# Overlapping the next layer's input norm, transposes and first loads with the end of the expert phase, and storing the final output per tile

A Trainium2 kernel in raw Bass, reviewed for correctness before it was run.

## The reference

~~~python
import math
import jax, jax.numpy as jnp
from jax import lax
import numpy as np
D_MODEL = 1024
BATCH = 1
SEQ = 256
DEPTH = 2
DEC_BATCH = 8
DEC_SEQ = 4
PAST_LEN = 2048
PAGE_SIZE = 128
CHUNK = 128
A_GROUPS = 8
A_GROUP_DIM = 128
D_A = A_GROUPS * A_GROUP_DIM
D_B = D_MODEL
CONV_W = 31
N_MEM = 256
M_HEADS = 4
M_HEAD_DIM = 256
D_M = M_HEADS * M_HEAD_DIM
PEER_HEADS = 8
PEER_KEY_DIM = 128
PEER_HALF = PEER_KEY_DIM // 2
N_KEYS = 128
N_EXPERTS = N_KEYS * N_KEYS
PEER_TOPK = 16
PEER_BLOCK = 256
EPS = 1e-6
SPLITS = [D_A, 2 * D_A, 2 * D_A + D_B, 2 * D_A + 2 * D_B, 2 * D_A + 2 * D_B + D_M,
          2 * D_A + 2 * D_B + D_M + D_MODEL, 2 * D_A + 2 * D_B + D_M + 2 * D_MODEL]
D_IN = 2 * D_A + 2 * D_B + D_M + 3 * D_MODEL
kernel_name = 'hybrid_sgu_conformer_peer_decoder_step'
def _rmsnorm(x, g):
    xf = x.astype(jnp.float32)
    y = xf * lax.rsqrt(jnp.mean(xf * xf, axis=-1, keepdims=True) + EPS)
    return (y * g.astype(jnp.float32)).astype(x.dtype)
def _layernorm(x, g, b):
    xf = x.astype(jnp.float32)
    mu = jnp.mean(xf, axis=-1, keepdims=True)
    var = jnp.mean(jnp.square(xf - mu), axis=-1, keepdims=True)
    y = (xf - mu) * lax.rsqrt(var + EPS)
    return (y * g.astype(jnp.float32) + b.astype(jnp.float32)).astype(x.dtype)
def _spatial_gate(u, v, ws, bs, ln_g, ln_b):
    n, t, _ = u.shape
    L = min(t, CHUNK)
    nc = t // L
    vn = _layernorm(v, ln_g, ln_b)
    vc = vn.reshape(n, nc, L, A_GROUPS, A_GROUP_DIM)
    w = jnp.tril(ws[:, :L, :L])
    s = jnp.einsum('gts,ncsgd->nctgd', w, vc) + bs[:, :L].T[None, None, :, :, None]
    return u * s.reshape(n, t, D_A), vn
def _causal_depthwise(x_ext, w, b):
    y = lax.conv_general_dilated(x_ext, w[:, None, :], (1,), 'VALID',
                                 dimension_numbers=('NWC', 'WIO', 'NWC'),
                                 feature_group_count=x_ext.shape[-1])
    return y + b
def _mem_attend(q, mk, mv):
    n, t, _ = q.shape
    qh = q.reshape(n, t, M_HEADS, M_HEAD_DIM)
    s = jnp.einsum('nthd,nmhd->nhtm', qh, mk).astype(jnp.float32) * (M_HEAD_DIM ** -0.5)
    p = jax.nn.softmax(s, axis=-1).astype(q.dtype)
    o = jnp.einsum('nhtm,nmhd->nthd', p, mv)
    return o.reshape(n, t, D_M)
def _mixing_sublayer(x, mem_k, mem_v, conv_past, w):
    xn = _rmsnorm(x, w['norm_mix_g'])
    h = xn @ w['w_in']
    u_a, v_a, val_b, gate_b, q_m, gl_a, gl_b, gl_m = jnp.split(h, SPLITS, axis=-1)
    y_a, vn = _spatial_gate(jax.nn.gelu(u_a, approximate=False), jax.nn.gelu(v_a, approximate=False),
                            w['a_ws'], w['a_bs'], w['a_ln_g'], w['a_ln_b'])
    glu = val_b * jax.nn.sigmoid(gate_b)
    ext = jnp.concatenate([conv_past, glu], axis=1)
    new_conv = ext[:, -(CONV_W - 1):]
    c = _causal_depthwise(ext, w['b_conv_w'], w['b_conv_b'])
    y_b = jax.nn.silu(_layernorm(c, w['b_ln_g'], w['b_ln_b']))
    y_m = _mem_attend(q_m, mem_k, mem_v)
    merged = (jax.nn.sigmoid(gl_a) * (y_a @ w['w_o_a'])
              + jax.nn.sigmoid(gl_b) * (y_b @ w['w_o_b'])
              + jax.nn.sigmoid(gl_m) * (y_m @ w['w_o_m']))
    return x + merged @ w['w_out'], vn, new_conv
def _peer(xn, wq, keys, u_tab, v_tab):
    n, t, d = xn.shape
    n_tok = n * t
    n_blk = -(-n_tok // PEER_BLOCK)
    pad = n_blk * PEER_BLOCK - n_tok
    xt = jnp.pad(xn.reshape(n_tok, d), ((0, pad), (0, 0))).reshape(n_blk, PEER_BLOCK, d)
    def block(xb):
        q = (xb @ wq).reshape(PEER_BLOCK, PEER_HEADS, 2, PEER_HALF)
        s = jnp.einsum('bhpk,hpnk->bhpn', q, keys)
        v1, i1 = lax.top_k(s[:, :, 0], PEER_TOPK)
        v2, i2 = lax.top_k(s[:, :, 1], PEER_TOPK)
        cand = (v1[..., :, None] + v2[..., None, :]).reshape(PEER_BLOCK, PEER_HEADS, PEER_TOPK * PEER_TOPK)
        cv, ci = lax.top_k(cand, PEER_TOPK)
        e1 = jnp.take_along_axis(i1, ci // PEER_TOPK, axis=-1)
        e2 = jnp.take_along_axis(i2, ci % PEER_TOPK, axis=-1)
        eid = e1 * N_KEYS + e2
        g = jax.nn.softmax(cv.astype(jnp.float32), axis=-1).astype(xb.dtype)
        hid = jax.nn.gelu(jnp.einsum('bd,bhkd->bhk', xb, u_tab[eid]), approximate=False)
        return jnp.einsum('bhk,bhkd->bd', g * hid, v_tab[eid])
    y = lax.map(block, xt)
    return y.reshape(n_blk * PEER_BLOCK, d)[:n_tok].reshape(n, t, d)
def setup_inputs(seed: int = 0) -> dict:
    key = jax.random.key(seed)
    ks = iter(jax.random.split(key, 40))
    f32 = jnp.float32
    def nrm(shape, scale):
        return jax.random.normal(next(ks), shape, f32) * scale
    def gain(shape):
        return 1.0 + 0.05 * jax.random.normal(next(ks), shape, f32)
    return {
        'x_prompt': nrm((BATCH, SEQ, D_MODEL), 1.0),
        'x_sample': nrm((DEC_BATCH, DEC_SEQ, D_MODEL), 1.0),
        'mem_prompt': nrm((BATCH, N_MEM, D_MODEL), 1.0),
        'cache_mem_k': nrm((DEPTH, DEC_BATCH, N_MEM, M_HEADS, M_HEAD_DIM), 1.0),
        'cache_mem_v': nrm((DEPTH, DEC_BATCH, N_MEM, M_HEADS, M_HEAD_DIM), 1.0),
        'state_conv': nrm((DEPTH, DEC_BATCH, CONV_W - 1, D_B), 0.5),
        'norm_mix_g': gain((DEPTH, D_MODEL)),
        'w_in': nrm((DEPTH, D_MODEL, D_IN), D_MODEL ** -0.5),
        'a_ln_g': gain((DEPTH, D_A)),
        'a_ln_b': nrm((DEPTH, D_A), 0.02),
        'a_ws': nrm((DEPTH, A_GROUPS, CHUNK, CHUNK), 0.5 * CHUNK ** -0.5),
        'a_bs': gain((DEPTH, A_GROUPS, CHUNK)),
        'b_conv_w': nrm((DEPTH, CONV_W, D_B), CONV_W ** -0.5),
        'b_conv_b': nrm((DEPTH, D_B), 0.02),
        'b_ln_g': gain((DEPTH, D_B)),
        'b_ln_b': nrm((DEPTH, D_B), 0.02),
        'mem_norm_g': gain((DEPTH, D_MODEL)),
        'w_mem_k': nrm((DEPTH, D_MODEL, D_M), D_MODEL ** -0.5),
        'w_mem_v': nrm((DEPTH, D_MODEL, D_M), D_MODEL ** -0.5),
        'w_o_a': nrm((DEPTH, D_A, D_MODEL), D_A ** -0.5),
        'w_o_b': nrm((DEPTH, D_B, D_MODEL), D_B ** -0.5),
        'w_o_m': nrm((DEPTH, D_M, D_MODEL), D_M ** -0.5),
        'w_out': nrm((DEPTH, D_MODEL, D_MODEL), 0.5 * D_MODEL ** -0.5),
        'norm_ffn_g': gain((DEPTH, D_MODEL)),
        'peer_wq': nrm((DEPTH, D_MODEL, PEER_HEADS * PEER_KEY_DIM), D_MODEL ** -0.5),
        'peer_keys': nrm((DEPTH, PEER_HEADS, 2, N_KEYS, PEER_HALF), PEER_HALF ** -0.5),
        'peer_u': nrm((DEPTH, N_EXPERTS, D_MODEL), D_MODEL ** -0.5),
        'peer_v': nrm((DEPTH, N_EXPERTS, D_MODEL), (PEER_HEADS * PEER_TOPK) ** -0.5),
        'final_norm_g': gain((D_MODEL,)),
    }
def reference(x_prompt, x_sample, mem_prompt, cache_mem_k, cache_mem_v, state_conv,
              norm_mix_g, w_in, a_ln_g, a_ln_b, a_ws, a_bs, b_conv_w, b_conv_b, b_ln_g, b_ln_b,
              mem_norm_g, w_mem_k, w_mem_v, w_o_a, w_o_b, w_o_m, w_out,
              norm_ffn_g, peer_wq, peer_keys, peer_u, peer_v, final_norm_g):
    xp, xs = x_prompt, x_sample
    n_p, n_mem = mem_prompt.shape[0], mem_prompt.shape[1]
    mk_p, mv_p, conv_p, conv_s, chunk_v_s = [], [], [], [], []
    for l in range(DEPTH):
        lw = {'norm_mix_g': norm_mix_g[l], 'w_in': w_in[l], 'a_ln_g': a_ln_g[l], 'a_ln_b': a_ln_b[l],
              'a_ws': a_ws[l], 'a_bs': a_bs[l], 'b_conv_w': b_conv_w[l], 'b_conv_b': b_conv_b[l],
              'b_ln_g': b_ln_g[l], 'b_ln_b': b_ln_b[l], 'w_o_a': w_o_a[l], 'w_o_b': w_o_b[l],
              'w_o_m': w_o_m[l], 'w_out': w_out[l]}
        mem_n = _rmsnorm(mem_prompt, mem_norm_g[l])
        kp = (mem_n @ w_mem_k[l]).reshape(n_p, n_mem, M_HEADS, M_HEAD_DIM)
        vp = (mem_n @ w_mem_v[l]).reshape(n_p, n_mem, M_HEADS, M_HEAD_DIM)
        zero_past = jnp.zeros((xp.shape[0], CONV_W - 1, D_B), xp.dtype)
        xp, _, cp = _mixing_sublayer(xp, kp, vp, zero_past, lw)
        xp = xp + _peer(_rmsnorm(xp, norm_ffn_g[l]), peer_wq[l], peer_keys[l], peer_u[l], peer_v[l])
        xs, vns, cs = _mixing_sublayer(xs, cache_mem_k[l], cache_mem_v[l], state_conv[l], lw)
        xs = xs + _peer(_rmsnorm(xs, norm_ffn_g[l]), peer_wq[l], peer_keys[l], peer_u[l], peer_v[l])
        mk_p.append(kp)
        mv_p.append(vp)
        conv_p.append(cp)
        conv_s.append(cs)
        chunk_v_s.append(vns)
    y_prompt = _rmsnorm(xp, final_norm_g)
    y_sample = _rmsnorm(xs, final_norm_g)
    new_mem_k_prompt = jnp.stack(mk_p)
    new_mem_v_prompt = jnp.stack(mv_p)
    new_conv_prompt = jnp.stack(conv_p)
    new_conv_sample = jnp.stack(conv_s)
    new_chunk_v_sample = jnp.stack(chunk_v_s)
    return (y_prompt, y_sample, new_mem_k_prompt, new_mem_v_prompt, new_conv_prompt, new_conv_sample, new_chunk_v_sample)
_drawn_inputs = setup_inputs
def setup_inputs(seed=0):
    import zlib
    import numpy as np
    out = dict(_drawn_inputs(seed))
    spreads = {}
    factors = {'a_ln_b': 2.787,
     'a_bs': 4.172,
     'b_conv_b': 4.812,
     'b_ln_g': 3.731,
     'b_ln_b': 8.0,
     'norm_ffn_g': 3.812}
    for name, (base, spread) in spreads.items():
        noise = np.random.default_rng([zlib.crc32(name.encode()), seed]).standard_normal(out[name].shape)
        drawn = base * np.exp(spread * noise) if base else spread * noise
        out[name] = __import__('jax').numpy.asarray(drawn.astype(out[name].dtype))
    for name, factor in factors.items():
        out[name] = (out[name] * factor).astype(out[name].dtype)
    return out
~~~

## The kernel before

This version passed the check below.

Parts that the change does not touch are left out, as marked.

~~~python
from contextlib import ExitStack
import numpy as np
import concourse.bass as bass
from concourse import mybir
F32 = mybir.dt.float32
U32 = mybir.dt.uint32
ALU = mybir.AluOpType
ACT = mybir.ActivationFunctionType
AX = mybir.AxisListType
P = 128
DEPTH = 2
D = 1024
KB = D // P
T_P, T_S = 256, 32
T = T_P + T_S
NSEQ, DSEQ = 8, 4
TILES = 3
CONV_W = 31
PAST = CONV_W - 1
M = 256
HEADS, HD = 4, 256
EPS = 1e-6
PH, NK, TOPK = 8, 128, 16
NEXP = NK * NK
STEPS = 2 * PH + 2
GROUPS = 4
NEG = -3.0e38
SCORES = [(0, 0), (1, 0), (0, 1), (1, 1)] + [(h, t) for h in range(2, PH) for t in range(2)] + [(r, 2) for r in range(2)]
WTILES = [("glu", 4), ("mk", 2), ("mv", 2), ("va", 2), ("ua", 2), ("q", 2), ("merge", 12), ("out", 2), ("wq", 2)]
NW = sum(n for _, n in WTILES)
WFIRST = {}
# ... lines 32 to 41 left out
WUSES = [sum(wslot(i) == s for i in range(NW)) for s in range(4)]
PER = dict(
# ... lines 44 to 46 left out
    pe_mk=8, pe_mv=4, kv=12, pe_va=6, va=6, lnv_var=1, ln_norm=3, ln_g=3, ln_done=3,
    pe_ua=8, ua=8, pe_q=8, q=8, pe_sgu=8, ya=8,
    pe_s=4, nm=5, pexp=9, p=5, pe_pt=5, pt=5, pe_o=4, o=5, qz=8, pe_sk=8, pz=8, pe_so=8, osel=4, pe_ot=1,
    pad_zero=1, conv=1, pe_csum=1, cd=1, csq=8, pe_csq=8, cn=1, yb=8,
    merged_zero=1, pe_mg=48, mg=24, mrep=1, pe_out=6, x_updated=6 + 2 * STEPS,
    pe_xt2=5, xnt2=5, pe_wq=PH + 1, pq=2 * PH + 1, qpad_zero=1, pe_sc=STEPS, score=STEPS,
    stage=STEPS, ids=STEPS, cmax=STEPS, gexp=STEPS, xcur=STEPS,
    dots=GROUPS * STEPS, gel=GROUPS * STEPS, diag=GROUPS * STEPS, v_used=GROUPS * STEPS, offset=1,
)
PRIME = dict(x_updated=1, mg=2, dots=GROUPS, v_used=GROUPS, diag=1)
def at(l, name, k):
    return l * PER[name] + (k + PRIME.get(name, 0))
def build(nc, x_in, consts_in, mem_in, cache_in, state_in, w_in, small_in, rows_in, fing_in, ws_in, wss_in, bs_in,
          keys_in, uv_in, y_out, memk_out, memv_out, convp_out, convs_out, vn_out):
    with ExitStack() as ctx:
        def sb(name, shape, dt=F32):
            return ctx.enter_context(nc.sbuf_tensor(name, shape, dt))
        def sem(name):
            return ctx.enter_context(nc.semaphore(name))
        S = {name: sem("s_" + name) for name in PER}
        w_landed = [sem(f"w_landed{i}") for i in range(4)]
        cache_landed = [sem(f"cache_landed{i}") for i in range(3)]
        uv_landed = [sem(f"uv_landed{g}") for g in range(GROUPS)]
        x_landed = [sem(f"x_landed{t}") for t in range(TILES)]
        consts_landed, small_landed, rows_landed = sem("consts_landed"), sem("small_landed"), sem("rows_landed")
        mem_landed, state_landed, ws_landed, bs_landed = sem("mem_landed"), sem("state_landed"), sem("ws_landed"), sem("bs_landed")
        keys_landed, fing_landed = sem("keys_landed"), sem("fing_landed")
        kv_stored, conv_stored, vn_stored, y_stored = sem("kv_stored"), sem("conv_stored"), sem("vn_stored"), sem("y_stored")
        sp_passed, pool_passed, dve_passed, pe_passed = sem("sp_passed"), sem("pool_passed"), sem("dve_passed"), sem("pe_passed")
        arena = sb("arena", [P, 32 * D])
        wbuf = [arena[:, 4096 * s:4096 * (s + 1)].rearrange("p (k c) -> p k c", k=KB) for s in range(4)]
        uvbuf = [arena[:, 2 * D * i:2 * D * (i + 1)] for i in (4, 5, 6, 7, 8, 9, 10, 11, 12, 0, 1, 2, 3, 13, 14, 15)]
        base = [TOPK * D]
        def cut(n):
            base[0] += n
            assert base[0] <= 32 * D
# ... lines 83 to 92 left out
        Y = [y_flat[:, m * KB * T:(m + 1) * KB * T].rearrange("p (c t) -> p c t", c=KB) for m in range(3)]
# ... lines 94 to 124 left out
        gsum, grec, ncmax = cut_small(1), cut_small(1), cut_small(1)
        gate = cut_small(32)
        hid = cut_small(32)
        gel = cut_small(32)
        kv_region = sb("kv", [P, 4 * D])
        kT = kv_region[:, 0:KB * M].rearrange("p (c t) -> p c t", c=KB)
        vmem = kv_region[:, KB * M:].rearrange("p (m d) -> p m d", m=2)
        keys = kv_region[:, 0:PH * M].rearrange("p (h n) -> p h n", h=PH)
        ffn_g = kv_region[:, 2 * D:3 * D]
        xcur = ffn_g
        diag = kv_region[:, 3 * D:4 * D].rearrange("p (i c) -> p i c", i=8)
        c_region = sb("cache", [P, 3 * 2 * D])
        cache = [c_region[:, 2 * D * i:2 * D * (i + 1)] for i in range(3)]
        scores = c_region[:, 0:STEPS * 256]
        stg = c_region[:, STEPS * 256:(STEPS + 1) * 256]
        cand = c_region[:, (STEPS + 1) * 256:(STEPS + 2) * 256]
        rest = c_region[:, (STEPS + 2) * 256:(STEPS + 3) * 256]
        onehot = c_region[:, (STEPS + 3) * 256:(STEPS + 5) * 256]
        consts = sb("consts", [P, 3 * P + P + 16])
        ident = consts[:, 0:P]
        ones = consts[:, 3 * P:4 * P]
# ... lines 146 to 154 left out
        eoff = stat[:, 38:39]
        idx_u = sb("idx_u", [P, 112], U32)
        ids = idx_u[:, 0:32]
        top_i = idx_u[:, 32:64]
        cand_i = idx_u[:, 64:80]
        ab_u = idx_u[:, 80:112]
        bank = [ctx.enter_context(nc.psum_tensor(f"bank{i}", [P, 512], F32)) for i in range(8)]
        block = ctx.enter_context(nc.Block())
        XT = [(0, 0, 4, 0), (0, 4, 4, 1), (1, 0, 4, 2), (1, 4, 4, 3), (2, 0, 8, 0)]
        TOK = [(0, 128), (128, 128), (256, 32)]
        def qz_cols(b, n):
            v = qz_flat[b].rearrange("p (h x) -> p h x", h=HEADS)[:, :, 0:256]
            return v.rearrange("p h (d c) -> p h d c", d=2)[:, :, :, 4 * n:4 * n + 4]
        def pz_cols(ap, n):
            return ap.rearrange("p (b c) -> p b c", b=8)[:, :, 4 * n:4 * n + 4]
        @block.sync
        def _(sp):
            for t in range(TILES):
                sp.dma_start(x[:, t], x_in[:, t]).then_inc(x_landed[t], 16)
            sp.dma_start(consts[:, :], consts_in).then_inc(consts_landed, 16)
            with sp.Fori(0, DEPTH) as l:
                def rows(ap, per, off, n=P):
                    return ap[bass.ds(l * per + off, n), :]
                def load_w(i):
                    sp.dma_start(arena[:, 4096 * wslot(i):4096 * (wslot(i) + 1)],
                                 rows(w_in, NW * P, i * P)).then_inc(w_landed[wslot(i)], 16)
                def load_cache(i):
                    sp.dma_start(cache[i % 3], rows(cache_in, 16 * P, i * P)).then_inc(cache_landed[i % 3], 16)
                sp.wait_ge(S["x_updated"], at(l, "x_updated", 0))
                sp.dma_start(small[:, :], rows(small_in, P, 0)).then_inc(small_landed, 16)
                load_w(0)
                sp.dma_start(vn_region[:, 0:KB * M], mem_in).then_inc(mem_landed, 16)
                load_w(1)
                sp.dma_start(ext_s_flat, rows(state_in, P, 0)).then_inc(state_landed, 16)
                load_w(2)
                load_w(3)
                sp.wait_ge(S["pe_xt"], at(l, "pe_xt", 5))
                sp.dma_start(xn_region[:, 0:2 * D], rows(rows_in, P, 0)[:, 0:2 * D]).then_inc(rows_landed, 16)
                sp.dma_start(wsT, rows(ws_in, P, 0).rearrange("p (g t) -> p g t", g=KB)).then_inc(ws_landed, 16)
                sp.dma_start(wsS[0:T_S], rows(wss_in, T_S, 0, T_S).rearrange("p (g t) -> p g t", g=KB)).then_inc(ws_landed, 16)
                for i in range(3):
# ... lines 196 to 212 left out
                sp.wait_ge(S["kv"], at(l, "kv", 12))
                sp.dma_start(rows(memk_out, P, 0), kv_region[:, 0:2 * D]).then_inc(kv_stored, 16)
                sp.dma_start(rows(memv_out, P, 0), kv_region[:, 2 * D:4 * D]).then_inc(kv_stored, 16)
                for i in range(14, 18):
                    load_next(i)
# ... lines 218 to 221 left out
                sp.wait_ge(S["ln_done"], at(l, "ln_done", 3))
                sp.dma_start(rows(vn_out, T_S, 0, T_S), vn[0:T_S, 2, :]).then_inc(vn_stored, 16)
                for i in range(18, NW):
                    load_next(i)
                sp.wait_ge(S["o"], at(l, "o", 5))
                sp.sem_inc(sp_passed, 1)
                sp.wait_ge(kv_stored, l * 32 + 32)
                sp.dma_start(kv_region[:, 0:2 * D], rows(keys_in, P, 0)).then_inc(keys_landed, 16)
                sp.dma_start(ffn_g, rows(rows_in, P, 0)[:, 2 * D:3 * D]).then_inc(keys_landed, 16)
            sp.wait_ge(S["x_updated"], DEPTH * PER["x_updated"] + 1)
            sp.dma_start(ffn_g, fing_in).then_inc(fing_landed, 16)
            sp.wait_ge(S["xrows"], DEPTH * PER["xrows"] + 3)
            sp.dma_start(y_out, xn_region[:, :]).then_inc(y_stored, 16)
            sp.wait_ge(kv_stored, DEPTH * 32)
            sp.wait_ge(conv_stored, DEPTH * 32)
            sp.wait_ge(vn_stored, DEPTH * 16)
            sp.wait_ge(y_stored, 16)
        @block.gpsimd
        def _(pool):
            with pool.Fori(0, DEPTH) as l:
                pool.wait_ge(S["x_updated"], at(l, "x_updated", 0))
                pool.sem_inc(pool_passed, 1)
                nc.gpsimd.memset(ext_p[:, :, 0:PAST], 0.0).then_inc(S["past_zero"], 1)
                pool.wait_ge(ws_landed, l * 32 + 32)
                pool.sem_inc(pool_passed, 1)
                nc.gpsimd.affine_select(out=wsT, in_=wsT, compare_op=ALU.is_ge, fill=0.0, base=0,
# ... lines 248 to 273 left out
                pool.wait_ge(S["ln_done"], at(l, "ln_done", 3))
                pool.dma_start(xn_region[0:1, 0:KB * 160], bs_in[bass.ds(l, 1), :]).then_inc(bs_landed, 16)
                pool.wait_ge(S["pt"], at(l, "pt", 5))
                pool.sem_inc(pool_passed, 1)
# ... lines 278 to 289 left out
                def gathers(s, q):
                    for g in range(GROUPS):
                        pool.wait_ge(S["ids"], at(l, "ids", s + 1))
                        pool.wait_ge(S["v_used"], at(l, "v_used", GROUPS * (s - 1) + g + 1))
                        if g == 0:
                            pool.wait_ge(S["pe_out"], at(l, "pe_out", 6))
# ... lines 296 to 309 left out
        def _(act):
            def A(out, in_, func, name, bias=0.0, scale=1.0, accum=None):
                ins = nc.scalar.activation(out, in_, func, bias=bias, scale=scale, **({} if accum is None else {"accum_out": accum}))
                return ins.then_inc(S[name], 1)
            act.wait_ge(consts_landed, 16)
            def row_squares(l, t, updated):
                act.wait_ge(x_landed[t], 16)
                act.wait_ge(S["x_updated"], at(l, "x_updated", updated))
                A(xn[:, t], x[:, t], ACT.Square, "squares", accum=ssq[:, t:t + 1])
            def row_root(l, t, done):
                act.wait_ge(S["meansq"], at(l, "meansq", done + t + 1))
                A(rt[:, t:t + 1], msq[:, t:t + 1], ACT.Sqrt, "roots")
            def norm_rows(l):
                for t in range(TILES):
                    row_squares(l, t, 0)
                for t in range(TILES):
                    row_root(l, t, 0)
            def root(l, out, in_):
                A(out, in_, ACT.Sqrt, "roots")
            with act.Fori(0, DEPTH) as l:
                norm_rows(l)
                for c in range(KB):
                    act.wait_ge(S["pe_glu"], at(l, "pe_glu", 2 * c + 1))
                    if c >= 2:
                        act.wait_ge(S["glu"], at(l, "glu", 2 * (c - 1)))
                    A(sg[:, c % 2], bank[2 * (c % 2)][:, 0:T], ACT.Sigmoid, "sig")
                    if c == 0:
                        act.wait_ge(mem_landed, l * 16 + 16)
                        A(kT, memT, ACT.Square, "memsq")
                    if c == 2:
# ... lines 340 to 395 left out
                with act.Fori(0, 3) as m:
                    for c in range(KB):
                        act.wait_ge(S["pe_mg"], at(l, "pe_mg", m * 16 + 2 * c + 1))
                        act.wait_ge(S["mg"], at(l, "mg", m * 8 + c - 1))
                        A(sg[:, c % 2], bank[2 * (c % 2)][:, 0:T], ACT.Sigmoid, "sig")
                def turned(*parts):
                    for i in parts:
                        t, k0, nk, b = XT[i]
                        a, n = TOK[t]
                        act.wait_ge(S["pe_xt2"], at(l, "pe_xt2", i + 1))
                        A(xnT[:, k0:k0 + nk, a:a + n], bank[b][:, 0:nk * n].rearrange("p (k t) -> p k t", k=nk), ACT.Copy, "xnt2")
                def stage(s):
                    act.wait_ge(S["ids"], at(l, "ids", s))
                    A(stg, scores[:, bass.ds(s * 256, 256)] if not isinstance(s, int) else scores[:, 256 * s:256 * (s + 1)], ACT.Copy, "stage")
                def gate_exp(s):
                    act.wait_ge(S["cmax"], at(l, "cmax", s + 1))
                    A(gexp, cand_v, ACT.Exp, "gexp", bias=ncmax, accum=gsum)
                def step(s, q, last, begun=False):
                    if not last and not begun:
                        stage(s + 1)
# ... lines 416 to 419 left out
                def gelu(s, q, g):
                    act.wait_ge(S["dots"], at(l, "dots", GROUPS * s + g + 1))
                    a = 16 * q + 4 * g
                    A(gel[:, a:a + 4], hid[:, a:a + 4], ACT.Gelu, "gel")
                def tile_of(j):
                    act.wait_ge(S["dots"], at(l, "dots", j * 8))
                    t = j // 4
                    A(xcur, xn_region[:, bass.ds(t * D, D)] if not isinstance(t, int) else xn[:, t], ACT.Copy, "xcur")
                    act.wait_ge(S["diag"], at(l, "diag", j * 8))
                    A(selcur, consts[:, bass.ds(t * P, P)] if not isinstance(t, int) else consts[:, P * t:P * (t + 1)], ACT.Copy, "xcur")
                def score(i):
                    h, t = SCORES[i]
                    s = PH * t + h
                    act.wait_ge(S["pe_sc"], at(l, "pe_sc", i + 1))
                    A(scores[:, 256 * s:256 * (s + 1)], bank[6 + i % 2 if i else 3][:, 0:256], ACT.Copy, "score")
                row_squares(l, 0, 2)
# ... lines 436 to 468 left out
                step(0, 0, False, begun=True)
                step(1, 1, False)
                tile_of(1)
                with act.Fori(1, STEPS // 2 - 1) as j:
                    step(j * 2, 0, False)
                    step(j * 2 + 1, 1, False)
                    tile_of(j + 1)
                step(STEPS - 2, 0, False)
                step(STEPS - 1, 1, True)
            norm_rows(DEPTH)
        @block.vector
        def _(dve):
            V = nc.vector
            for name in ("x_updated", "mg", "dots", "diag"):
                dve.sem_inc(S[name], PRIME[name])
            V.memset(eoff, 0.0)
            dve.wait_ge(consts_landed, 16)
            for t in range(TILES):
                dve.wait_ge(x_landed[t], 16)
            def inv_norm(l, k, roots_before):
                for t in range(TILES):
                    dve.wait_ge(S["squares"], at(l, "squares", k + t + 1))
                    V.tensor_scalar(msq[:, t:t + 1], ssq[:, t:t + 1], 1.0 / D, EPS, ALU.mult, ALU.add).then_inc(S["meansq"], 1)
                for t in range(TILES):
                    dve.wait_ge(S["roots"], at(l, "roots", roots_before + t + 1))
                    V.reciprocal(rstd[:, t:t + 1], rt[:, t:t + 1]).then_inc(S["rstd"], 1)
                    dve.drain()
                    yield t
            def one_over_root(l, k):
                dve.wait_ge(S["roots"], at(l, "roots", k))
                V.reciprocal(rstd, rt).then_inc(S["rstd"], 1)
                dve.drain()
            with dve.Fori(0, DEPTH) as l:
                for t in inv_norm(l, 0, 0):
                    V.tensor_scalar(xn[:, t], x[:, t], rstd[:, t:t + 1], None, ALU.mult).then_inc(S["xrows"], 1)
                dve.wait_ge(small_landed, l * 16 + 16)
                for i, (t, k0, nk, b) in enumerate(XT):
                    a, n = TOK[t]
                    dve.wait_ge(S["pe_xt"], at(l, "pe_xt", i + 1))
                    V.tensor_tensor(xnT[:, k0:k0 + nk, a:a + n], bank[b][:, 0:nk * n].rearrange("p (k t) -> p k t", k=nk),
                                    g_mix[:, k0:k0 + nk].unsqueeze(2).to_broadcast([P, nk, n]), ALU.mult).then_inc(S["xnt"], 1)
                def memory_sum():
                    dve.wait_ge(S["pe_memsq"], at(l, "pe_memsq", 1))
                    V.tensor_scalar(rb[:, 0:M], bank[4][:, 0:M], 1.0 / D, EPS, ALU.mult, ALU.add).then_inc(S["varsum"], 1)
                def memory_norm():
                    dve.wait_ge(S["roots"], at(l, "roots", 4))
                    V.reciprocal(rb[:, 0:M], rb[:, 0:M]).then_inc(S["rstd"], 1)
                    dve.drain()
                    for k in range(KB):
                        V.scalar_tensor_tensor(out=memT[:, k], in0=memT[:, k], scalar=g_mem[:, k:k + 1], in1=rb[:, 0:M],
# ... lines 519 to 561 left out
                for t, n in enumerate((P, P, T_S)):
                    V.tensor_scalar(vn[0:n, t], vn[0:n, t], mv[0:n, t, 0:1], rstd[0:n, t:t + 1], ALU.subtract, ALU.mult).then_inc(S["ln_norm"], 1)
                def att_max(h):
                    dve.wait_ge(S["pe_s"], at(l, "pe_s", h + 1))
                    V.tensor_reduce(rmax, bank[4 + h % 2][:, :].rearrange("p (t m) -> p t m", t=2), AX.X, ALU.max)
                    dve.drain()
                    V.tensor_scalar(nmax, rmax, -HD ** -0.5, None, ALU.mult).then_inc(S["nm"], 1)
                def att_norm(h):
                    dve.wait_ge(S["pexp"], at(l, "pexp", 2 * h + 2))
                    V.reciprocal(rinv, rsum)
                    dve.drain()
                    pr = prob.rearrange("p (t m) -> p t m", t=2)
                    V.tensor_tensor(pr, pr, rinv.unsqueeze(2).to_broadcast([P, 2, M]), ALU.mult).then_inc(S["p"], 1)
                att_max(0)
                att_norm(0)
# ... lines 577 to 586 left out
                att_norm(3)
                dve.wait_ge(S["roots"], at(l, "roots", 6))
                V.reciprocal(rb, rb).then_inc(S["rstd"], 1)
                dve.drain()
                V.tensor_tensor(yB, yB, rb.unsqueeze(1).to_broadcast([P, KB, T]), ALU.mult).then_inc(S["cn"], 1)
                dve.wait_ge(S["pe_sk"], at(l, "pe_sk", 8))
                V.tensor_reduce(rmax[:, 0:1], bank[3][:, 0:256], AX.X, ALU.max)
                dve.drain()
                V.tensor_scalar(nmax[:, 0:1], rmax[:, 0:1], -HD ** -0.5, None, ALU.mult).then_inc(S["nm"], 1)
                dve.wait_ge(S["pexp"], at(l, "pexp", 9))
                V.reciprocal(rinv[:, 0:1], rsum[:, 0:1])
                dve.drain()
                V.tensor_scalar(prob[:, 256:512], prob[:, 256:512], rinv[:, 0:1], None, ALU.mult).then_inc(S["p"], 1)
                for g in range(KB):
                    dve.wait_ge(S["pe_sgu"], at(l, "pe_sgu", g + 1))
# ... lines 602 to 604 left out
                with dve.Fori(0, 3) as m:
                    for c in range(KB):
# ... lines 607 to 609 left out
                        dve.drain()
                        V.tensor_tensor(merged[:, c, 0:T], merged[:, c, 0:T], sg[:, c % 2], ALU.add).then_inc(S["mg"], 1)
                dve.drain()
                src = merged[:, :, T_P:T].unsqueeze(2).to_broadcast([P, KB, 3, T_S])
                V.tensor_copy(merged[:, :, T:384].rearrange("p c (j t) -> p c j t", j=3), src).then_inc(S["mrep"], 1)
                def add_out(t):
                    for r in (2 * t, 2 * t + 1):
                        dve.wait_ge(S["pe_out"], at(l, "pe_out", r + 1))
                        xs = x[:, t, 512 * (r % 2):512 * (r % 2 + 1)]
                        V.tensor_tensor(xs, xs, bank[4 + r % 4][:, :], ALU.add).then_inc(S["x_updated"], 1)
                def ffn_norm(t):
                    dve.wait_ge(S["squares"], at(l, "squares", 3 + t + 1))
                    V.tensor_scalar(msq[:, t:t + 1], ssq[:, t:t + 1], 1.0 / D, EPS, ALU.mult, ALU.add).then_inc(S["meansq"], 1)
                    dve.wait_ge(S["roots"], at(l, "roots", 6 + t + 1))
                    V.reciprocal(rstd[:, t:t + 1], rt[:, t:t + 1]).then_inc(S["rstd"], 1)
                    dve.drain()
                    V.scalar_tensor_tensor(out=xn[:, t], in0=x[:, t], scalar=rstd[:, t:t + 1], in1=ffn_g,
                                           op0=ALU.mult, op1=ALU.mult).then_inc(S["xrows"], 1)
                def top16(vals, idx, src, scratch):
                    V.max(vals[:, 0:8], src)
# ... lines 630 to 648 left out
                def pick_experts(q):
                    top16(cand_v, cand_i, cand, rest)
                    dve.drain()
                    V.tensor_scalar(ncmax, cand_v[:, 0:1], -1.0, None, ALU.mult).then_inc(S["cmax"], 1)
                    V.tensor_scalar(ab_u[:, 0:16], cand_i, 4, None, ALU.logical_shift_right)
                    V.tensor_scalar(ab_u[:, 16:32], cand_i, 15, None, ALU.bitwise_and)
# ... lines 655 to 668 left out
                    dve.drain()
                    V.tensor_scalar(ids[:, 16 * q:16 * q + 16], eid_f, eoff, None, ALU.add).then_inc(S["ids"], 1)
                def diags(s, q, g):
                    dve.wait_ge(S["gel"], at(l, "gel", GROUPS * s + g + 1))
                    dve.wait_ge(S["v_used"], at(l, "v_used", GROUPS * s + g - 1))
                    for i in range(4):
                        a = 16 * q + 4 * g + i
                        ins = V.tensor_scalar(diag[:, 4 * (g % 2) + i], selcur, gel[:, a:a + 1], gate[:, a:a + 1], ALU.mult, ALU.mult)
                    ins.then_inc(S["diag"], 1)
                def gates(s, q):
                    dve.wait_ge(S["gexp"], at(l, "gexp", s + 1))
# ... lines 680 to 682 left out
                    dve.drain()
                def dots(s, q, g):
                    dve.wait_ge(uv_landed[g], l * (64 * STEPS) + (s * 64 + 64))
                    for i in range(4 * g, 4 * g + 4):
                        ins = V.tensor_tensor_reduce(out=uvbuf[i][:, 0:D], in0=uvbuf[i][:, 0:D], in1=xcur, scale=1.0, scalar=0.0,
                                                     op0=ALU.mult, op1=ALU.add, accum_out=hid[:, 16 * q + i:16 * q + i + 1])
                    ins.then_inc(S["dots"], 1)
                def add_share(s, q, tile):
                    dve.wait_ge(S["v_used"], at(l, "v_used", GROUPS * s + GROUPS))
                    for n in range(2):
                        if isinstance(tile, int):
                            xs = x[:, tile, 512 * n:512 * (n + 1)]
                        else:
                            xs = x[:, :, :].rearrange("p t d -> p (t d)")[:, bass.ds(tile * D + 512 * n, 512)]
                        V.tensor_tensor(xs, xs, bank[2 * q + n][:, :], ALU.add).then_inc(S["x_updated"], 1)
                    dve.drain()
                def step(s, q, last, before=None):
                    dots(s, q, 0)
                    if not last:
# ... lines 702 to 711 left out
                    dots(s, q, 3)
                    if not last:
                        gates(s + 1, 1 - q)
                    diags(s, q, 3)
                def pair(j, last):
                    s = j * 2
                    tile = j // 4
                    dve.wait_ge(S["xcur"], at(l, "xcur", j * 2 + 2))
                    step(s, 0, False)
                    step(s + 1, 1, last, (s, 0, tile))
                    add_share(s + 1, 1, tile)
                add_out(0)
                dve.wait_ge(keys_landed, l * 32 + 32)
                ffn_norm(0)
                add_out(1)
                pick_halves(0)
                pick_experts(0)
                ffn_norm(1)
                add_out(2)
                ffn_norm(2)
                gates(0, 0)
                with dve.Fori(0, STEPS // 2 - 1) as j:
                    pair(j, False)
                pair(STEPS // 2 - 1, True)
                V.tensor_scalar(eoff, eoff, float(NEXP), None, ALU.add).then_inc(S["offset"], 1)
                dve.drain()
            dve.wait_ge(fing_landed, 16)
            for t in inv_norm(DEPTH, 0, 0):
                V.scalar_tensor_tensor(out=xn[:, t], in0=x[:, t], scalar=rstd[:, t:t + 1], in1=ffn_g,
                                       op0=ALU.mult, op1=ALU.mult).then_inc(S["xrows"], 1)
        @block.tensor
        def _(pe):
            MM = nc.tensor.matmul
            pe.sem_inc(S["v_used"], PRIME["v_used"])
            pe.wait_ge(consts_landed, 16)
            with pe.Fori(0, DEPTH) as l:
                def tile_in(i):
                    pe.wait_ge(w_landed[wslot(i)], l * (16 * WUSES[wslot(i)]) + 16 * (wuse(i) + 1))
                    return wbuf[wslot(i)]
                def down(out, w, b, rhs):
                    for k in range(KB):
                        ins = MM(out, w[:, k, P * b:P * (b + 1)], rhs[:, k], start=k == 0, stop=k == KB - 1)
                    return ins
                def transposes(rows_before, name, parts):
                    for i in parts:
                        t, k0, nk, b = XT[i]
                        n = TOK[t][1]
                        pe.wait_ge(S["xrows"], at(l, "xrows", rows_before + t + 1))
                        if i == 4:
                            out_of = "xnt" if name == "pe_xt" else "xnt2"
                            pe.wait_ge(S[out_of], at(l, out_of, 1))
                            pe.sem_inc(pe_passed, 1)
                        for k in range(nk):
                            ins = nc.tensor.transpose(bank[b][:, n * k:n * (k + 1)], xn[0:n, t, P * (k0 + k):P * (k0 + k + 1)], ident[0:n, 0:n])
                        ins.then_inc(S[name], 1)
                pe.wait_ge(S["x_updated"], at(l, "x_updated", 0))
                transposes(0, "pe_xt", range(5))
                pe.wait_ge(S["xnt"], at(l, "xnt", 5))
                for c in range(KB):
                    if c % 2 == 0:
                        w = tile_in(WFIRST["glu"] + c // 2)
                    if c >= 2:
                        pe.wait_ge(S["glu"], at(l, "glu", 2 * (c - 1)))
                    for v in range(2):
                        down(bank[2 * (c % 2) + v][:, 0:T], w, 2 * (c % 2) + v, xnT).then_inc(S["pe_glu"], 1)
                    if c == 1:
                        pe.wait_ge(S["memsq"], at(l, "memsq", 1))
# ... lines 779 to 808 left out
                for b in range(KB):
# ... lines 810 to 813 left out
                    else:
                        pe.wait_ge(S["ua"], at(l, "ua", b - 3))
                    down(bank[b % 4][:, 0:T], w, b % 4, xnT).then_inc(S["pe_ua"], 1)
                for b in range(KB):
                    if b % 4 == 0:
# ... lines 819 to 821 left out
                    else:
                        pe.wait_ge(S["q"], at(l, "q", b - 3))
                    down(bank[4 + b % 4][:, 0:T], w, b % 4, xnT).then_inc(S["pe_q"], 1)
                pe.wait_ge(S["q"], at(l, "q", 8))
                def att_scores(h):
# ... lines 827 to 851 left out
                def sample_scores(n):
                    pe.wait_ge(S["qz"], at(l, "qz", n + 1))
                    pe.wait_ge(cache_landed[n % 3], l * (16 * (6 if n % 3 == 0 else 5)) + 16 * (n // 3 + 1))
                    kc = cache[n % 3].rearrange("p (c t) -> p c t", c=KB)
                    for c in range(KB):
# ... lines 857 to 910 left out
                for n in range(NSEQ):
                    i = 8 + n
                    pe.wait_ge(S["pz"], at(l, "pz", n + 1))
                    pe.wait_ge(cache_landed[i % 3], l * (16 * (6 if i % 3 == 0 else 5)) + 16 * (i // 3 + 1))
                    vc = cache[i % 3].rearrange("p (m d) -> p m d", m=2)
                    for m in range(2):
# ... lines 917 to 929 left out
                with pe.Fori(0, 3) as m:
                    for c in range(KB):
                        i = WFIRST["merge"] + c // 2
                        if c % 2 == 0:
                            s = wslot(i)
                            pe.wait_ge(w_landed[s], l * (16 * WUSES[s]) + (m * 16 + 16 * (wuse(i) + 1)))
                        pe.wait_ge(S["mg"], at(l, "mg", m * 8 + c - 1))
                        if c == 2:
                            pe.wait_ge(S["o"], at(l, "o", 5))
# ... lines 939 to 947 left out
                        ins.then_inc(S["pe_mg"], 1)
                pe.wait_ge(S["mg"], at(l, "mg", 24))
                w = [tile_in(WFIRST["out"] + i) for i in range(2)]
                def project(r):
                    if r == 4:
                        pe.wait_ge(S["mrep"], at(l, "mrep", 1))
                    if r >= 4:
                        pe.wait_ge(S["x_updated"], at(l, "x_updated", r - 3))
                    for k in range(KB):
                        ins = MM(bank[4 + r % 4][:, :], merged[:, k, P * (r // 2):P * (r // 2 + 1)], w[r % 2][:, k, :], start=k == 0, stop=k == KB - 1)
# ... lines 958 to 963 left out
                def score(i):
# ... lines 965 to 967 left out
                        pe.wait_ge(S["score"], at(l, "score", i - 1))
                    if t < 2:
                        MM(out, pqT[:, h, P * t:P * (t + 1)], keys[:, h], start=True, stop=True).then_inc(S["pe_sc"], 1)
                    else:
                        for j in range(4):
                            ins = MM(out, qpad[:, 2 * j + h], keys[:, 2 * j + h], start=j == 0, stop=j == 3)
                        ins.then_inc(S["pe_sc"], 1)
                for r in range(3):
                    project(r)
                transposes(3, "pe_xt2", (0, 1))
                project(3)
                pe.wait_ge(S["xnt2"], at(l, "xnt2", 2))
                query(0, bank[2][:, 0:P], 0, P)
                pe.wait_ge(keys_landed, l * 32 + 32)
                pe.wait_ge(S["pq"], at(l, "pq", 1))
                score(0)
                project(4)
                project(5)
                pe.wait_ge(S["score"], at(l, "score", 1))
                transposes(3, "pe_xt2", (2, 3, 4))
                pe.wait_ge(S["xnt2"], at(l, "xnt2", 5))
                pe.wait_ge(S["x_updated"], at(l, "x_updated", 6))
                for h in range(PH):
                    if h >= 2:
                        pe.wait_ge(S["pq"], at(l, "pq", 2 * (h - 1) + 1))
                    a = P if h == 0 else 0
                    query(h, bank[4 + h % 2][:, a:T], a, T)
                    if h == 2:
                        pe.wait_ge(S["pq"], at(l, "pq", 5))
# ... lines 997 to 1000 left out
                with pe.Fori(0, STEPS // 2) as j:
                    for q in range(2):
                        s = j * 2 + q
                        pe.wait_ge(S["x_updated"], at(l, "x_updated", s * 2 + 4))
                        for g in range(GROUPS):
                            pe.wait_ge(S["diag"], at(l, "diag", GROUPS * s + g + 1))
                            pe.wait_ge(uv_landed[g], l * (64 * STEPS) + (s * 64 + 64))
                            for i in range(4):
                                for n in range(2):
                                    ins = MM(bank[2 * q + n][:, :], diag[:, 4 * (g % 2) + i], uvbuf[4 * g + i][:, D + 512 * n:D + 512 * (n + 1)],
                                             start=g == 0 and i == 0, stop=g == GROUPS - 1 and i == 3)
                            ins.then_inc(S["v_used"], 1)
def kernel(**inputs):
    import concourse.bacc as bacc
    from concourse.bass_utils import run_bass_kernel_spmd
    I = {k: np.asarray(v) for k, v in inputs.items()}
    L = DEPTH
# ... lines 1018 to 1024 left out
    sel[:, 2] = np.tile(np.eye(T_S), (4, 4))
    consts = np.concatenate([sel.reshape(P, -1), np.ones((P, P)), np.tile(np.arange(16), (P, 1))], axis=1).astype(np.float32)
# ... lines 1027 to 1058 left out
    bs = np.concatenate([I["a_bs"], np.tile(I["a_bs"][:, :, :DSEQ], (1, 1, NSEQ))], axis=2)
# ... lines 1060 to 1076 left out
    args = {k: nc.dram_tensor(k, a.shape, mybir.dt.from_np(a.dtype), kind="ExternalInput").ap() for k, a in arrays.items()}
    args.update({k: nc.dram_tensor(k, s, F32, kind="ExternalOutput").ap() for k, s in outs.items()})
# ... lines 1079 to 1090 left out
~~~

## The change

The change removes the idle stretch between layers. Tiles 0 and 1 are final once the last pair of expert steps begins, so their RMS norm runs there, and their transposes follow into banks that the last step does not use. The small parameters and first weight tile load before the last group finishes, and only tile 2 is normed at the top of a layer. At the end, the final gain lands in the dead key region, and each tile of y is stored as soon as it is scaled.

~~~diff
--- before.py
+++ after.py
@@ -52,9 +52,9 @@
     pe_xt2=5, xnt2=5, pe_wq=PH + 1, pq=2 * PH + 1, qpad_zero=1, pe_sc=STEPS, score=STEPS,
     stage=STEPS, ids=STEPS, cmax=STEPS, gexp=STEPS, xcur=STEPS,
     dots=GROUPS * STEPS, gel=GROUPS * STEPS, diag=GROUPS * STEPS, v_used=GROUPS * STEPS, offset=1,
 )
-PRIME = dict(x_updated=1, mg=2, dots=GROUPS, v_used=GROUPS, diag=1)
+PRIME = dict(x_updated=5, mg=2, dots=GROUPS, v_used=GROUPS, diag=1)
 def at(l, name, k):
     return l * PER[name] + (k + PRIME.get(name, 0))
 def build(nc, x_in, consts_in, mem_in, cache_in, state_in, w_in, small_in, rows_in, fing_in, ws_in, wss_in, bs_in,
           keys_in, uv_in, y_out, memk_out, memv_out, convp_out, convs_out, vn_out):
@@ -69,9 +69,9 @@
         uv_landed = [sem(f"uv_landed{g}") for g in range(GROUPS)]
         x_landed = [sem(f"x_landed{t}") for t in range(TILES)]
         consts_landed, small_landed, rows_landed = sem("consts_landed"), sem("small_landed"), sem("rows_landed")
         mem_landed, state_landed, ws_landed, bs_landed = sem("mem_landed"), sem("state_landed"), sem("ws_landed"), sem("bs_landed")
-        keys_landed, fing_landed = sem("keys_landed"), sem("fing_landed")
+        keys_landed, fing_landed, y_rows = sem("keys_landed"), sem("fing_landed"), sem("y_rows")
         kv_stored, conv_stored, vn_stored, y_stored = sem("kv_stored"), sem("conv_stored"), sem("vn_stored"), sem("y_stored")
         sp_passed, pool_passed, dve_passed, pe_passed = sem("sp_passed"), sem("pool_passed"), sem("dve_passed"), sem("pe_passed")
         arena = sb("arena", [P, 32 * D])
         wbuf = [arena[:, 4096 * s:4096 * (s + 1)].rearrange("p (k c) -> p k c", k=KB) for s in range(4)]
@@ -130,8 +130,9 @@
         kT = kv_region[:, 0:KB * M].rearrange("p (c t) -> p c t", c=KB)
         vmem = kv_region[:, KB * M:].rearrange("p (m d) -> p m d", m=2)
         keys = kv_region[:, 0:PH * M].rearrange("p (h n) -> p h n", h=PH)
         ffn_g = kv_region[:, 2 * D:3 * D]
+        fing = kv_region[:, 0:D]
         xcur = ffn_g
         diag = kv_region[:, 3 * D:4 * D].rearrange("p (i c) -> p i c", i=8)
         c_region = sb("cache", [P, 3 * 2 * D])
         cache = [c_region[:, 2 * D * i:2 * D * (i + 1)] for i in range(3)]
@@ -160,30 +161,34 @@
         ab_u = idx_u[:, 80:112]
         bank = [ctx.enter_context(nc.psum_tensor(f"bank{i}", [P, 512], F32)) for i in range(8)]
         block = ctx.enter_context(nc.Block())
         XT = [(0, 0, 4, 0), (0, 4, 4, 1), (1, 0, 4, 2), (1, 4, 4, 3), (2, 0, 8, 0)]
+        XT_BANK = (0, 1, 4, 5, 6)
+        XT2_BANK = [b for _, _, _, b in XT]
         TOK = [(0, 128), (128, 128), (256, 32)]
         def qz_cols(b, n):
             v = qz_flat[b].rearrange("p (h x) -> p h x", h=HEADS)[:, :, 0:256]
             return v.rearrange("p h (d c) -> p h d c", d=2)[:, :, :, 4 * n:4 * n + 4]
         def pz_cols(ap, n):
             return ap.rearrange("p (b c) -> p b c", b=8)[:, :, 4 * n:4 * n + 4]
         @block.sync
         def _(sp):
-            for t in range(TILES):
+            sp.dma_start(x[:, 0], x_in[:, 0]).then_inc(x_landed[0], 16)
+            sp.dma_start(consts[:, :], consts_in).then_inc(consts_landed, 16)
+            for t in range(1, TILES):
                 sp.dma_start(x[:, t], x_in[:, t]).then_inc(x_landed[t], 16)
-            sp.dma_start(consts[:, :], consts_in).then_inc(consts_landed, 16)
             with sp.Fori(0, DEPTH) as l:
                 def rows(ap, per, off, n=P):
                     return ap[bass.ds(l * per + off, n), :]
                 def load_w(i):
                     sp.dma_start(arena[:, 4096 * wslot(i):4096 * (wslot(i) + 1)],
                                  rows(w_in, NW * P, i * P)).then_inc(w_landed[wslot(i)], 16)
                 def load_cache(i):
                     sp.dma_start(cache[i % 3], rows(cache_in, 16 * P, i * P)).then_inc(cache_landed[i % 3], 16)
-                sp.wait_ge(S["x_updated"], at(l, "x_updated", 0))
+                sp.wait_ge(S["v_used"], at(l, "v_used", -1))
                 sp.dma_start(small[:, :], rows(small_in, P, 0)).then_inc(small_landed, 16)
                 load_w(0)
+                sp.wait_ge(S["x_updated"], at(l, "x_updated", 0))
                 sp.dma_start(vn_region[:, 0:KB * M], mem_in).then_inc(mem_landed, 16)
                 load_w(1)
                 sp.dma_start(ext_s_flat, rows(state_in, P, 0)).then_inc(state_landed, 16)
                 load_w(2)
@@ -227,16 +232,17 @@
                 sp.sem_inc(sp_passed, 1)
                 sp.wait_ge(kv_stored, l * 32 + 32)
                 sp.dma_start(kv_region[:, 0:2 * D], rows(keys_in, P, 0)).then_inc(keys_landed, 16)
                 sp.dma_start(ffn_g, rows(rows_in, P, 0)[:, 2 * D:3 * D]).then_inc(keys_landed, 16)
-            sp.wait_ge(S["x_updated"], DEPTH * PER["x_updated"] + 1)
-            sp.dma_start(ffn_g, fing_in).then_inc(fing_landed, 16)
-            sp.wait_ge(S["xrows"], DEPTH * PER["xrows"] + 3)
-            sp.dma_start(y_out, xn_region[:, :]).then_inc(y_stored, 16)
+            sp.wait_ge(S["pe_sc"], DEPTH * PER["pe_sc"])
+            sp.dma_start(fing, fing_in).then_inc(fing_landed, 16)
+            for t in range(TILES):
+                sp.wait_ge(y_rows, t + 1)
+                sp.dma_start(y_out[:, D * t:D * (t + 1)], xn[:, t]).then_inc(y_stored, 16)
             sp.wait_ge(kv_stored, DEPTH * 32)
             sp.wait_ge(conv_stored, DEPTH * 32)
             sp.wait_ge(vn_stored, DEPTH * 16)
-            sp.wait_ge(y_stored, 16)
+            sp.wait_ge(y_stored, 16 * TILES)
         @block.gpsimd
         def _(pool):
             with pool.Fori(0, DEPTH) as l:
                 pool.wait_ge(S["x_updated"], at(l, "x_updated", 0))
@@ -318,17 +324,17 @@
                 A(xn[:, t], x[:, t], ACT.Square, "squares", accum=ssq[:, t:t + 1])
             def row_root(l, t, done):
                 act.wait_ge(S["meansq"], at(l, "meansq", done + t + 1))
                 A(rt[:, t:t + 1], msq[:, t:t + 1], ACT.Sqrt, "roots")
-            def norm_rows(l):
-                for t in range(TILES):
-                    row_squares(l, t, 0)
-                for t in range(TILES):
+            def norm_rows(l, tiles, updated):
+                for t in tiles:
+                    row_squares(l, t, updated)
                     row_root(l, t, 0)
             def root(l, out, in_):
                 A(out, in_, ACT.Sqrt, "roots")
+            norm_rows(0, (0, 1), 0)
             with act.Fori(0, DEPTH) as l:
-                norm_rows(l)
+                norm_rows(l, (2,), 0)
                 for c in range(KB):
                     act.wait_ge(S["pe_glu"], at(l, "pe_glu", 2 * c + 1))
                     if c >= 2:
                         act.wait_ge(S["glu"], at(l, "glu", 2 * (c - 1)))
@@ -474,9 +480,10 @@
                     step(j * 2 + 1, 1, False)
                     tile_of(j + 1)
                 step(STEPS - 2, 0, False)
                 step(STEPS - 1, 1, True)
-            norm_rows(DEPTH)
+                norm_rows(l + 1, (0, 1), -4)
+            norm_rows(DEPTH, (2,), 0)
         @block.vector
         def _(dve):
             V = nc.vector
             for name in ("x_updated", "mg", "dots", "diag"):
@@ -484,30 +491,33 @@
             V.memset(eoff, 0.0)
             dve.wait_ge(consts_landed, 16)
             for t in range(TILES):
                 dve.wait_ge(x_landed[t], 16)
-            def inv_norm(l, k, roots_before):
-                for t in range(TILES):
-                    dve.wait_ge(S["squares"], at(l, "squares", k + t + 1))
+            def mix_norm(l, tiles):
+                for t in tiles:
+                    dve.wait_ge(S["squares"], at(l, "squares", t + 1))
                     V.tensor_scalar(msq[:, t:t + 1], ssq[:, t:t + 1], 1.0 / D, EPS, ALU.mult, ALU.add).then_inc(S["meansq"], 1)
-                for t in range(TILES):
-                    dve.wait_ge(S["roots"], at(l, "roots", roots_before + t + 1))
+                    dve.wait_ge(S["roots"], at(l, "roots", t + 1))
                     V.reciprocal(rstd[:, t:t + 1], rt[:, t:t + 1]).then_inc(S["rstd"], 1)
                     dve.drain()
-                    yield t
+                    V.tensor_scalar(xn[:, t], x[:, t], rstd[:, t:t + 1], None, ALU.mult).then_inc(S["xrows"], 1)
             def one_over_root(l, k):
                 dve.wait_ge(S["roots"], at(l, "roots", k))
                 V.reciprocal(rstd, rt).then_inc(S["rstd"], 1)
                 dve.drain()
+            mix_norm(0, (0, 1))
             with dve.Fori(0, DEPTH) as l:
-                for t in inv_norm(l, 0, 0):
-                    V.tensor_scalar(xn[:, t], x[:, t], rstd[:, t:t + 1], None, ALU.mult).then_inc(S["xrows"], 1)
                 dve.wait_ge(small_landed, l * 16 + 16)
-                for i, (t, k0, nk, b) in enumerate(XT):
-                    a, n = TOK[t]
-                    dve.wait_ge(S["pe_xt"], at(l, "pe_xt", i + 1))
-                    V.tensor_tensor(xnT[:, k0:k0 + nk, a:a + n], bank[b][:, 0:nk * n].rearrange("p (k t) -> p k t", k=nk),
-                                    g_mix[:, k0:k0 + nk].unsqueeze(2).to_broadcast([P, nk, n]), ALU.mult).then_inc(S["xnt"], 1)
+                def turned(*parts):
+                    for i in parts:
+                        t, k0, nk, _ = XT[i]
+                        a, n = TOK[t]
+                        dve.wait_ge(S["pe_xt"], at(l, "pe_xt", i + 1))
+                        V.tensor_tensor(xnT[:, k0:k0 + nk, a:a + n], bank[XT_BANK[i]][:, 0:nk * n].rearrange("p (k t) -> p k t", k=nk),
+                                        g_mix[:, k0:k0 + nk].unsqueeze(2).to_broadcast([P, nk, n]), ALU.mult).then_inc(S["xnt"], 1)
+                turned(0, 1)
+                mix_norm(l, (2,))
+                turned(2, 3, 4)
                 def memory_sum():
                     dve.wait_ge(S["pe_memsq"], at(l, "pe_memsq", 1))
                     V.tensor_scalar(rb[:, 0:M], bank[4][:, 0:M], 1.0 / D, EPS, ALU.mult, ALU.add).then_inc(S["varsum"], 1)
                 def memory_norm():
@@ -718,8 +728,10 @@
                     tile = j // 4
                     dve.wait_ge(S["xcur"], at(l, "xcur", j * 2 + 2))
                     step(s, 0, False)
                     step(s + 1, 1, last, (s, 0, tile))
+                    if last:
+                        mix_norm(l + 1, (0, 1))
                     add_share(s + 1, 1, tile)
                 add_out(0)
                 dve.wait_ge(keys_landed, l * 32 + 32)
                 ffn_norm(0)
@@ -734,12 +746,13 @@
                     pair(j, False)
                 pair(STEPS // 2 - 1, True)
                 V.tensor_scalar(eoff, eoff, float(NEXP), None, ALU.add).then_inc(S["offset"], 1)
                 dve.drain()
+            mix_norm(DEPTH, (2,))
             dve.wait_ge(fing_landed, 16)
-            for t in inv_norm(DEPTH, 0, 0):
-                V.scalar_tensor_tensor(out=xn[:, t], in0=x[:, t], scalar=rstd[:, t:t + 1], in1=ffn_g,
-                                       op0=ALU.mult, op1=ALU.mult).then_inc(S["xrows"], 1)
+            dve.drain()
+            for t in range(TILES):
+                V.tensor_tensor(xn[:, t], xn[:, t], fing, ALU.mult).then_inc(y_rows, 1)
         @block.tensor
         def _(pe):
             MM = nc.tensor.matmul
             pe.sem_inc(S["v_used"], PRIME["v_used"])
@@ -751,22 +764,23 @@
                 def down(out, w, b, rhs):
                     for k in range(KB):
                         ins = MM(out, w[:, k, P * b:P * (b + 1)], rhs[:, k], start=k == 0, stop=k == KB - 1)
                     return ins
-                def transposes(rows_before, name, parts):
+                def transposes(rows_before, name, parts, banks):
                     for i in parts:
-                        t, k0, nk, b = XT[i]
+                        t, k0, nk, _ = XT[i]
                         n = TOK[t][1]
                         pe.wait_ge(S["xrows"], at(l, "xrows", rows_before + t + 1))
                         if i == 4:
-                            out_of = "xnt" if name == "pe_xt" else "xnt2"
-                            pe.wait_ge(S[out_of], at(l, out_of, 1))
+                            if rows_before:
+                                pe.wait_ge(S["xnt2"], at(l, "xnt2", 1))
                             pe.sem_inc(pe_passed, 1)
                         for k in range(nk):
-                            ins = nc.tensor.transpose(bank[b][:, n * k:n * (k + 1)], xn[0:n, t, P * (k0 + k):P * (k0 + k + 1)], ident[0:n, 0:n])
+                            ins = nc.tensor.transpose(bank[banks[i]][:, n * k:n * (k + 1)], xn[0:n, t, P * (k0 + k):P * (k0 + k + 1)],
+                                                      ident[0:n, 0:n])
                         ins.then_inc(S[name], 1)
-                pe.wait_ge(S["x_updated"], at(l, "x_updated", 0))
-                transposes(0, "pe_xt", range(5))
+                pe.wait_ge(S["x_updated"], at(l, "x_updated", -2))
+                transposes(0, "pe_xt", range(5), XT_BANK)
                 pe.wait_ge(S["xnt"], at(l, "xnt", 5))
                 for c in range(KB):
                     if c % 2 == 0:
                         w = tile_in(WFIRST["glu"] + c // 2)
@@ -973,9 +987,9 @@
                             ins = MM(out, qpad[:, 2 * j + h], keys[:, 2 * j + h], start=j == 0, stop=j == 3)
                         ins.then_inc(S["pe_sc"], 1)
                 for r in range(3):
                     project(r)
-                transposes(3, "pe_xt2", (0, 1))
+                transposes(3, "pe_xt2", (0, 1), XT2_BANK)
                 project(3)
                 pe.wait_ge(S["xnt2"], at(l, "xnt2", 2))
                 query(0, bank[2][:, 0:P], 0, P)
                 pe.wait_ge(keys_landed, l * 32 + 32)
@@ -983,9 +997,9 @@
                 score(0)
                 project(4)
                 project(5)
                 pe.wait_ge(S["score"], at(l, "score", 1))
-                transposes(3, "pe_xt2", (2, 3, 4))
+                transposes(3, "pe_xt2", (2, 3, 4), XT2_BANK)
                 pe.wait_ge(S["xnt2"], at(l, "xnt2", 5))
                 pe.wait_ge(S["x_updated"], at(l, "x_updated", 6))
                 for h in range(PH):
                     if h >= 2:
~~~

## The check

The check is the build for the chip, then a run in the instruction-level simulator with its race detector on. The run must end, and the outputs must be finite and agree with the reference within bounds. The ways it can end:

A. it passes
B. a data race: two accesses to the same memory (SBUF, PSUM or DRAM) that nothing orders, a PSUM bank conflict among them
C. a semaphore race: a wait that different increments can meet, or an increment or clear that is not ordered with a wait and can change what the wait sees
D. deadlock or hang: instructions wait on each other for ever, whether the build finds the cycle, the simulator stops, or the run times out
E. NaN or inf turns up in an output or on the way
F. wrong values: finite, but they differ from the reference by more than the check allows
G. a read of memory that was never written or still holds another tile's data, or an access out of bounds
H. the build refuses the kernel: no space, an operand or instruction that the hardware rules do not allow, or a check of the builder such as low-precision accumulation
I. the chip stops the program with an error

## The review, before the run

**x_updated counts.** Each layer adds 6 + 2·18 = 42, and the prime is now 5.
- ACT's `norm_rows(l + 1, (0, 1), -4)` waits at l=0 for 42+1 = 43. That is 5+6+32, the value after the share of s=15. `tile = j // 4` sends s=16 and 17 to tile 2, so tiles 0 and 1 are final.
- PE's `-2` waits for 45, after the share of s=16.
- At l=0 the lowest waits are 3 and 5, and the prime of 5 meets both. All other uses go through `at`, so they shift together.

**PSUM banks.** Step 17 accumulates in banks 2 and 3, which `add_share(17)` reads.
- `XT_BANK = (0, 1, 4, 5, 6)` avoids both. Banks 0 and 1 were read by `add_share(16)`, which the `-2` wait covers.
- Banks 4 to 6 last held queries and scores. Their evacuation precedes the diag increments PE has already waited on.
- Banks 2 and 3 are next written by the glu matmuls. Those follow `xnt` 5, hence `xrows` 3, which DVE issues after `add_share(17)`. Part 4 has its own bank, so dropping its `xnt` wait is safe. The `xnt2` path keeps its wait and old banks.

**xn.** ACT's Square overwrites tiles 0 and 1 during the last pair. `tile_of(8)` has already copied tile 2 to `xcur`, and the dots read only `xcur`. The second set of transposes finished long before. DVE rewrites xn after `squares`, PE reads after `xrows`, and the rows DMA waits for `pe_xt` 5.

**Statistics.** squares, meansq and roots keep their order, two entries at the old layer's end and the third at the top. `mix_norm` drains between the reciprocal and its use, and the in-place final multiply has a drain before it. The Trainium skill's VectorE page requires ordering for such same-engine reads after writes.

**Deadlock.** ACT reaches the norm after the last gelu, and DVE reaches `mix_norm` after `diags(17, 3)`, which needs that gelu and PE's `v_used` for group 1 of step 17. They then alternate square, meansq, root, reciprocal. `add_share(17)` comes next and needs only PE. At the top, DVE's `turned(0, 1)` needs `xrows` 1 and the small load. SP's `v_used` wait of 3 is met by the prime of 4. No cycle.

**Early weight load.** `at(1, "v_used", -1)` = 75 of 76, so groups 0 to 2 of s=17 are done. Slot 0 is arena blocks 0 and 1, that is `uvbuf[9]` and `uvbuf[10]`, both in group 2. This assumes `wslot(0)` is 0, which fits the gather's `pe_out` wait before overwriting blocks 4 to 7. Blocks 2 and 3 include `uvbuf[12]` of group 3, but `load_w(1)` still waits for `x_updated`.

**Final gain and stores.** `fing` covers half of `keys`. `pe_sc` = 36 means the last score has read them, and xcur and diag occupy other columns. `y_rows` reaches 3, and `y_stored` is awaited at 48 for three DMAs.

**Least trusted place.** `sp.dma_start(small[:, :], …)` now runs after group 2 rather than after everything. Group 3 may still write `hid` and read `gel` and `gate`, which come from `cut_small(32)`, whose definition is left out.
- If that helper cuts from `small`, the DMA races `diags(17, 1, 3)` and can corrupt tile 2.
- The name invites that reading. However, the DMA fills the whole tensor from `small_in`, so cutting scratch from it would require a deliberate overlay.
- With a separate region, the parameters have no reader in the expert phase. This cannot be closed from the shown lines.

Numerics and shapes are unchanged: the final product is still x·rstd·g, and the y slices are [128, 1024].

Chances: A 70%, B 16%, C 2%, D 3%, E 1%, F 5%, G 1%, H 1%, I 1%.

Forecast: A

## The result

The version passed the check.

## Why

The change starts layer l+1 work while step 17 of layer l still runs. As far as the printed lines show, it holds because each early start comes after the last conflicting access, by a semaphore count or by the order of an engine's own instructions.

**Rows of x.** The first wait in the tail is `norm_rows(l + 1, (0, 1), -4)`. `x_updated` grows by 42 per layer and starts at 5, so the ACT wait is 43 when l is 0. That equals 5, plus 6 from `add_out`, plus 32 from the shares of steps 0 to 15. Steps 16 and 17 have `tile = j // 4` equal to 2, so tiles 0 and 1 are final. An offset of -6 would make the target 41, which no longer counts tile 1's last share; ACT would then rely on coming after its gelu waits on `dots`, which DVE raises after that share.

**The prime.** A negative offset makes the waits at l = 0 smaller, not larger. The larger prime keeps PE's target positive at l = 0: it is 3 with the prime of 5 and would be -1 with the old prime of 1. The pre-loop norm has offset 0, so its target equals the prime whatever that is. All shown x_updated waits go through `at`, so they moved together. A literal target such as the deleted `DEPTH * PER["x_updated"] + 1` would have passed four increments early.

**PSUM.** PE enters the transposes after `at(l, "x_updated", -2)`, which is 45 at l = 1, the value after the share of step 16. Banks 0 and 1 have then been read. Step 17 still owns banks 2 and 3, and `XT_BANK = (0, 1, 4, 5, 6)` avoids them. With the old banks, parts 2 and 3 could have overwritten step 17's sums before `add_share` read them. Part 4 no longer shares bank 0 with part 0, so its `xnt` wait could go. The `xnt2` path still shares bank 0 and keeps its wait.

**Arena.** `at(1, "v_used", -1)` is 75 of 76, so only group 3 of step 17 is outstanding. Group 3 holds blocks 3, 13, 14 and 15. If `load_w(0)` fills slot 0, it writes blocks 0 and 1, which are `uvbuf[9]` and `uvbuf[10]` of group 2. `load_w(1)` may touch block 3, and it stays behind `x_updated`.

**Progress.** DVE calls `mix_norm(l + 1, (0, 1))` before `add_share(s + 1, 1, tile)`. By then `diags` for step 17 are issued, so PE can finish without the norm. ACT reaches the norm after its last gelu. At the top, `turned(0, 1)` needs from PE only parts 0 and 1, and PE issues those before it waits for tile 2.

**Final output.** `fing` lies in the first quarter of `kv_region`, under half of `keys`. The wait `DEPTH * PER["pe_sc"]` is 36, so no score still reads it. Loading into `ffn_g` at that point could have overwritten `xcur` under the dots. The added `dve.drain()` orders the norm's write of xn before the in-place multiply. SP stores each tile after `y_rows` and awaits 48 for three stores.

**Not settled.** The definitions of `cut_small` and `wslot` are left out. A clean run with the race detector on speaks against an overlap between the early `small` load and `hid`, `gel` or `gate`, but does not show the layout. The slips above were not run, and no timing is shown, so any gain is open.

## On a chip

The pass leaves open whether the explicit `dve.drain()` calls give the same ordering on silicon: the Trainium skill's VectorE page reports stale same-engine reads when no semaphore stands between two operations, while its PSUM page says a drain instruction waits for the engine to go idle. No chip run and no timing is shown, so both that ordering and the hoped-for overlap are not run on hardware.

## The review in hindsight

The forecast was right. The deciding step was turning the offsets into values: 43 for ACT, 45 for PE and 75 of 76 for SP, and naming for each what was still in flight. From those numbers the use of banks 0 and 1, the avoidance of banks 2 and 3 and, if `wslot(0)` is 0, the use of arena blocks 0 and 1 could be checked.

The place it trusted least, the early load of `small`, could not be closed because `cut_small` is left out. Saying so and leaving 16% on B was fair, and the clean race-detector run now speaks against that overlap.

One step was thinner than the rest: "Their evacuation precedes the diag increments PE has already waited on" quotes no line. For scores the likely chain, whose `score` and `gelu` calls are left out, is that ACT's `score` copies come before its gelu calls, `diags` waits on `gel`, and PE waits on `diag`. For queries the evacuating code is partly left out, so `pq` could not be followed to the end.

## What to carry to other kernels

When work is moved ahead of a phase's end, turn each new wait into a number and list what is still in flight at that value; then check that no bank or buffer the early work writes is still in use there, and that none it reads is still being written. When a semaphore's prime changes, look for any wait that does not go through the shared helper. When a buffer is overlaid to allow an earlier load, find the last reader of the old contents and the live neighbours in the same region. On VectorE a read after a write by an earlier instruction needs its own ordering, as the Trainium skill's VectorE page says.
